# A change to a kernel

A Trainium2 kernel in Tile. Each change is traced through the code before it is run; then its result is given, and at the end why.

## The inputs

From the reference program:

~~~python
D_MODEL = 2048
BATCH = 1
SEQ = 256
DEPTH = 1
DEC_BATCH = 1
DEC_SEQ = 512
PAST_LEN = 128
H_A = 8
DK_A = 128
DV_A = 128
W_A = H_A * DV_A
CONV_DIM = 2 * H_A * DK_A + H_A * DV_A
KCONV = 5
CHUNK = 64
H_B = 8
Q_LORA = 1536
KV_LORA = 512
D_NOPE = 128
D_ROPE = 64
DV_B = 128
W_B = H_B * DV_B
Q_BLOCK = 128
ROPE_THETA = 10000.0
EPS = 1e-6
IN_SPLITS = (CONV_DIM, W_A, H_A, H_A, H_A, H_A, Q_LORA, KV_LORA, D_ROPE, W_B, D_MODEL, D_MODEL)
N_IN = sum(IN_SPLITS)
kernel_name = 'hybrid_gdn_mla_gated_encoder'
_drawn_inputs = setup_inputs
def setup_inputs(seed: int = 0) -> dict:
    key = jax.random.key(seed)
    ks = jax.random.split(key, 24)
    nrm = lambda k, shape, fan: jax.random.normal(k, shape, jnp.float32) * (fan ** -0.5)
    gain = lambda k, shape: 1.0 + 0.02 * jax.random.normal(k, shape, jnp.float32)
    def dt_bias(k):
        dt = jnp.exp(jax.random.uniform(k, (DEPTH, H_A), jnp.float32) * (math.log(0.1) - math.log(0.001)) + math.log(0.001))
        return dt + jnp.log(-jnp.expm1(-dt))
    def a_log(k):
        return jnp.log(jax.random.uniform(k, (DEPTH, H_A), jnp.float32, 1.0, 16.0))
    return {
        'x_prompt': jax.random.normal(ks[0], (BATCH, SEQ, D_MODEL), jnp.float32),
        'x_sample': jax.random.normal(ks[1], (DEC_BATCH, DEC_SEQ, D_MODEL), jnp.float32),
        'norm_in': gain(ks[2], (DEPTH, D_MODEL)),
        'w_in': nrm(ks[3], (DEPTH, D_MODEL, N_IN), D_MODEL),
        'conv_w': nrm(ks[4], (DEPTH, KCONV, CONV_DIM), KCONV),
        'a_log_f': a_log(ks[5]),
        'dt_bias_f': dt_bias(ks[6]),
        'a_log_b': a_log(ks[7]),
        'dt_bias_b': dt_bias(ks[8]),
        'o_norm_a': gain(ks[9], (DEPTH, DV_A)),
        'q_a_norm': gain(ks[10], (DEPTH, Q_LORA)),
        'w_q_b': nrm(ks[11], (DEPTH, Q_LORA, H_B * (D_NOPE + D_ROPE)), Q_LORA),
        'kv_a_norm': gain(ks[12], (DEPTH, KV_LORA)),
        'w_kv_b': nrm(ks[13], (DEPTH, KV_LORA, H_B * (D_NOPE + DV_B)), KV_LORA),
        'w_pa': nrm(ks[14], (DEPTH, W_A, D_MODEL), W_A),
        'w_pb': nrm(ks[15], (DEPTH, W_B, D_MODEL), W_B),
        'w_out': nrm(ks[16], (DEPTH, D_MODEL, D_MODEL), D_MODEL),
        'norm_f': gain(ks[17], (D_MODEL,)),
    }
def setup_inputs(seed=0):
    import zlib
    import numpy as np
    out = dict(_drawn_inputs(seed))
    spreads = {}
    factors = {'norm_in': 5.514, 'o_norm_a': 28.193, 'q_a_norm': 8.0, 'kv_a_norm': 8.0, 'norm_f': 7.974}
    for name, (base, spread) in spreads.items():
        noise = np.random.default_rng([zlib.crc32(name.encode()), seed]).standard_normal(out[name].shape)
        drawn = base * np.exp(spread * noise) if base else spread * noise
        out[name] = __import__('jax').numpy.asarray(drawn.astype(out[name].dtype))
    for name, factor in factors.items():
        out[name] = (out[name] * factor).astype(out[name].dtype)
    return out
~~~

## The kernel

This version passes the check below. Parts that the changes do not touch are left out, as marked.

~~~python
from contextlib import ExitStack
import numpy as np
import concourse.bass as bass
import concourse.tile as tile
from concourse import mybir
F32 = mybir.dt.float32
F32R = mybir.dt.float32r
AF = mybir.ActivationFunctionType
ALU = mybir.AluOpType
AX = mybir.AxisListType
PSUM = bass.MemoryType.PSUM
DRAM = bass.MemoryType.DRAM
P = 128
T = 768
NS = 512
D = 2048
KT = D // P
H = 8
NCH = T // P
SEQS = ((0, 1, 2, 3), (4, 5))
EPS = 1e-6
HALVES = ((0, 512), (512, 256))
HT = T // 2
CW = 512
WAIT = 2300.0
STEP = 3000.0
PACE = 46000.0
# ... lines 28 to 41 stand in the diff
        self.tc, self.nc, self.a = tc, tc.nc, a
        self.es = ExitStack()
        self.lo_turn = 0
        self.clock = 0.0
        self.tasks = []
        self.count = 0
        self.last_pe = None
        self.heads_on = False
        self.nosync = mybir.DependencyInfo(mybir.DependencyClass.NoSync, mybir.DependencyReason.DATA)
    def pin(self, ins, cost):
        if self.last_pe is not None:
# ... lines 53 to 58 stand in the diff
        self.pin(ins, 2.5 + (max(n, 2 * m) if rhs.dtype == F32R else 4 * max(n, m)) / 2.4)
    def tr(self, out, in_, identity):
        self.pin(self.nc.tensor.transpose(out, in_, identity), 110)
    def spawn(self, gen, wait=0.0):
        self.count += 1
        self.tasks.append((self.clock + wait, self.count, gen))
    def step_tasks(self, force=False):
# ... lines 66 to 73 left out
        try:
            w = next(t[2])
            self.tasks.append((self.clock + w, t[1], t[2]))
# ... lines 77 to 79 left out
    def run(self, main):
        for want in main:
            while self.step_tasks():
# ... lines 83 to 86 left out
    def pool(self, name, bufs=1, space=None, es=None, side=None):
        kw = {k: v for k, v in (("space", space), ("side", side)) if v is not None}
        if space is None:
            kw["reuse_waits"] = "tile"
        return (es or self.es).enter_context(self.tc.tile_pool(name=name, bufs=bufs, **kw))
    def apsum(self):
        return self.aux.tile([P, 512], F32, name="aps", tag="a")
    def evt(self):
        return self.ev.tile([P, T], F32, name="evt", tag="ev", bufs=3)
    def setup(self):
# ... lines 97 to 101 left out
        self.gin, self.gq, self.gkv, self.ona = cols[:, 0:16], cols[:, 16:28], cols[:, 28:32], cols[:, 32:33]
        self.convw = cols[:, 33:153].rearrange("p (t k) -> p t k", k=5)
        self.nf = cols[:, 153:169]
        self.ngin = c.tile([P, KT], F32, name="ngin")
# ... lines 106 to 112 left out
        self.lat_d = self.dram.tile([16, P, T], F32, name="lat_d")
# ... lines 114 to 134 left out
    def weights7(self, src):
        nc = self.nc
        raw = self.wp.tile([P, CW], F32, name="wraw", tag="wraw", bufs=3)
        nc.sync.dma_start(raw, src)
        raw = raw.rearrange("p (b c) -> p b c", b=4)
        out = []
        hi, lo = (self.wp.tile([P, CW], F32R, name=n, tag=n, bufs=3).rearrange("p (b c) -> p b c", b=4) for n in ("whi", "wlo"))
        nc.scalar.copy(hi[:, 1:], raw[:, 1:])
        nc.vector.tensor_tensor(lo[:, 1:], raw[:, 1:], hi[:, 1:].bitcast(F32), op=ALU.subtract)
        thi, tlo = (self.wq.tile([P, 4, P], F32R, name=n, bufs=2) for n in ("Thi", "Tlo"))
        t = self.scratch()
        tt = lambda o, x, y: nc.vector.tensor_tensor(o, x, y, op=ALU.subtract)
        tt(t[:, 1], raw[:, 0], raw[:, 1])
        tt(t[:, 2], raw[:, 3], raw[:, 0])
        tt(t[:, 0], raw[:, 3], t[:, 1])
        tt(t[:, 3], raw[:, 2], t[:, 0])
        nc.scalar.copy(thi, t)
        nc.gpsimd.tensor_tensor(tlo, t, thi.bitcast(F32), op=ALU.subtract)
        return (hi, lo), (thi, tlo)
    def seven(self, done, ahead):
        nc = self.nc
        n = len(self.sx)
        ps = [self.seven_ps.tile([P, 512], F32, name=f"P{i}")[:, :HT] for i in range(7)]
        for j in range(n):
            ahead()
            w = self.w7.pop(0)
            for p, (g, b, x) in zip(ps, self.SEVEN):
                hi, lo = w[g]
                xh, xl = self.sx[j][x]
                for i, (wt, xt) in enumerate(((hi, xh), (lo, xh), (hi, xl))):
                    self.mm(p, wt[:, b], xt, start=(j == 0 and i == 0), stop=(j == n - 1 and i == 2))
                    yield
            if j in self.after:
                self.after[j]()
        f = [self.feature() for _ in range(2)]
        f11, f21, f12, f22 = f[0][:, :HT], f[0][:, HT:T], f[1][:, :HT], f[1][:, HT:T]
        add = lambda eng, out, a, b: eng.tensor_tensor(out, a, b, op=ALU.add)
        s15 = self.pair()
        s1, s5 = s15[:, 0], s15[:, 1]
        nc.scalar.copy(s1, ps[0])
        add(nc.vector, f11, ps[1], s1)
        add(nc.vector, f12, ps[2], s1)
        add(nc.vector, f22, ps[3], f12)
        nc.scalar.copy(s5, ps[4])
        add(nc.vector, f21, ps[5], f22)
        add(nc.vector, f12, ps[6], f12)
        add(nc.gpsimd, f22, f22, s5)
        add(nc.gpsimd, f12, f12, s5)
        def finish():
            yield 4000
            for i in range(2):
# ... lines 186 to 191 stand in the diff
        for j in range(n):
            xa, xb = (sp.tile([P, T], F32, name=s, bufs=2) for s in ("xa", "xb"))
# ... lines 194 to 224 stand in the diff
        nc.vector.reciprocal(r, r)
        yield 24000
        for c0, m in ((0, 4), (4, 2)):
            bp = self.aux1.tile([P, 512], F32, name="bp")
            for n in range(c0, c0 + m):
                self.mm(bp[:, (n - c0) * P:(n - c0 + 1) * P], r[:, n:n + 1].broadcast_to([P, P]), self.ident, start=True, stop=True)
# ... lines 231 to 234 left out
        cv = self.pool("cv", es=self.ses)
        self.pad = cv.tile([P, 776], F32, name="pad")
        nc.gpsimd.memset(self.pad, 0.0)
    def phase0(self, pairs):
        nc, a = self.nc, self.a
        n = KT // 2
        self.wp = self.pool("wp")
        self.xa = self.pool("xa", es=self.xes, side="right")
        es = ExitStack()
        sp = self.pool("sx", es=es, side="right")
        two = lambda pool, sh, name: tuple(pool.tile(sh, F32R, name=name + x) for x in "hl")
        A = [two(self.xa, [P, HT], f"A{j}") for j in range(n)]
        B = [two(self.xa, [P, 2, HT], f"B{j}") for j in range(n)]
        S = {j: two(self.xa if j < 2 else sp, [P, 4, HT], f"S{j}") for j in list(range(2)) + list(reversed(range(2, n)))}
        self.sxt = [(A[j], B[j], S[j]) for j in range(n)]
        self.sx = []
        for j in range(n):
            d = {"A11": A[j], "A12": tuple(t[:, 0] for t in B[j]), "A22": tuple(t[:, 1] for t in B[j])}
            d.update({s: tuple(t[:, i] for t in S[j]) for i, s in enumerate(("S1", "S2", "S4", "S3"))})
            self.sx.append(d)
        self.wq = self.pool("wq", es=es)
        self.scratch = lambda: self.wq.tile([P, 4, P], F32, name="T", bufs=2)
        self.seven_ps = self.pool("p7", 1, PSUM, es)
        self.aux1 = self.pool("aux1", 1, PSUM, es)
        self.w7 = []
        steps = iter([(i, j) for i, _ in pairs for j in range(n)])
# ... lines 261 to 270 stand in the diff
                prepare()
        def ahead():
            prepare()
            if next(combos, 1) is not None:
                self.startup_done()
        def opened():
            self.startup_done = lambda: None
            ses.close()
# ... lines 279 to 282 left out
            self.sq = self.pool("sq", es=es)
            self.pair = lambda: self.sq.tile([P, 2, HT], F32, name="s15")
            self.feature = lambda: self.sq.tile([P, 776], F32, name="f", bufs=3)
            self.acc = self.sq.tile([P, T], F32, name="acc")
            self.vcol, self.qcol = (self.const.tile([P, NCH], F32, name=n) for n in ("vcol", "qcol"))
            self.one = self.const.tile([P, 1], F32, name="one")
            nc.gpsimd.memset(self.one, 1.0)
# ... lines 290 to 295 stand in the diff
        for i, done in pairs:
# ... lines 297 to 303 stand in the diff
        self.work_pools()
        self.setup2()
        self.xs = []
        for k in range(KT):
            j = k % n
            t1, t2 = (A[j], self.C[j]) if k < n else tuple(tuple(t[:, i] for t in B[j]) for i in range(2))
            self.xs.append([(0, HT) + t1, (512, HT) + t2])
    def rest_of_x(self, k0, S):
        for k in (k0, k0 + 1):
            raw = self.pad[:, 388 * (k % 2):388 * (k % 2) + HT]
            self.nc.sync.dma_start(raw, self.a["xT"][k][:, HT:])
            hi, lo = (t[:, k % 4] for t in S[k // 4])
            self.halves(hi, lo, raw, self.gin[:, k:k + 1])
            self.C.append((hi, lo))
    def first_weights(self):
        m = 4 * 96
        self.w0 = [self.weights(self.a["w0"][:, c * m:(c + 1) * m], m) for c in range(2)]
    def weights(self, src, n=CW, eng=None):
        nc = self.nc
        raw = self.wp.tile([P, CW], F32, name="wraw", tag="wraw", bufs=3)
        nc.sync.dma_start(raw[:, :n], src)
        hi = self.wp.tile([P, CW], F32R, name="whi", tag="whi", bufs=3)
        lo = self.wp.tile([P, CW], F32R, name="wlo", tag="wlo", bufs=3)
        nc.scalar.copy(hi[:, :n], raw[:, :n])
        if eng is None:
            eng = nc.gpsimd if self.lo_turn % 3 or self.heads_on else nc.vector
# ... lines 330 to 332 left out
    def project(self, src, nkt, xs, m=P, chunks=None):
        ps = self.main.tile([P, 1024], F32, name="ps", tag="ps")
        per = CW // P
        for c0 in range(0, nkt, per):
            hi, lo = chunks[c0 // per] if chunks and c0 // per < len(chunks) else self.weights(src[:, c0 * m:(c0 + per) * m], per * m)
# ... lines 338 to 348 left out
    def halves(self, dst_h, dst_l, src, g=None, eng=None):
        nc = self.nc
        if g is None:
            nc.scalar.copy(dst_h, src)
            (eng or nc.vector).tensor_tensor(dst_l, src, dst_h.bitcast(F32), op=ALU.subtract)
        else:
            nc.scalar.activation(dst_h, src, AF.Copy, scale=g)
            nc.vector.scalar_tensor_tensor(dst_l, src, g, dst_h.bitcast(F32), op0=ALU.mult, op1=ALU.subtract)
    def three(self, ps, lhs, rhs, ls, rs, start, stop):
        for i, (l, r) in enumerate(((0, 0), (0, 1), (1, 0))):
            self.mm(ps, lhs[l][ls], rhs[r][rs], start=(start and i == 0), stop=(stop and i == 2))
    def parts(self, t):
        return [(o, n, t[0][:, o:o + n], t[1][:, o:o + n]) for o, n in HALVES]
    def rows(self, col, out):
# ... lines 363 to 376 left out
    def gates(self, ps):
# ... lines 378 to 401 left out
        nc.vector.tensor_tensor(u, u, d, op=ALU.subtract)
        nc.vector.scalar_tensor_tensor(av, av, 0.0, u, op0=ALU.max, op1=ALU.add)
# ... lines 404 to 407 left out
        nc.vector.tensor_tensor(self.glo, gcol, self.ghi.bitcast(F32), op=ALU.subtract)
# ... lines 409 to 411 left out
        for i, m in enumerate((self.mUI, self.mLI, self.SL, self.SU, self.ones, self.ones)):
            o = (i % 2) * 8
            self.mm(cv[:, i], m, gcol[:, :, o:o + 8], start=True, stop=True)
# ... lines 415 to 417 left out
    def conv(self, ct, f):
        nc, pad, w = self.nc, self.pad, self.convw
        for t, n in ((0, NS), (NS, T - NS)):
            c = t + 2 + 4 * (t >= NS)
            nc.vector.tensor_tensor(pad[:, c:c + n], f[:, t:t + n], self.rstd[:, t:t + n], op=ALU.mult)
        yield 2000
# ... lines 424 to 430 stand in the diff
        nc.sync.dma_start(self.qkv_d[ct][:, NS:T], f[:, NS + 4:T + 4])
    def gdn_setup(self):
        nc, gp = self.nc, self.gp
        self.X = [gp.tile([P, NCH, P], F32, name=f"X{d}") for d in range(2)]
# ... lines 435 to 438 left out
    def gdn(self):
        nc, gp, heads, last = self.nc, self.gp, self.heads, -PACE
        for h in range(H):
            heads.append(dict(h=h, prev=heads[-1] if h else None, merged=0, left=4))
        self.spawn(self.gdn_ahead())
        for h, s in enumerate(heads):
            while h > 1 and not heads[h - 2].get("chained"):
                yield 500
            kq = s["kq"] = gp.tile([P, 2, T], F32, name="kq", bufs=2)
            for i, t in enumerate((8 + h, h)):
                nc.sync.dma_start(kq[:, i, :], self.qkv_d[t])
            yield 4000
            while not s.get("decayed") or self.clock < last + PACE or (h and not heads[h - 1].get("placed")):
                yield 500
            last = self.clock
            yield from self.gdn_front(s)
# ... lines 455 to 462 left out
    def gdn_inverse(self, s):
        gp = self.gp
        R = yield from self.gdn_blocks(s)
# ... lines 466 to 482 left out
    def gdn_decays(self, s):
        nc, gp, h = self.nc, self.gp, s["h"]
        E = s["E"] = gp.tile([P, 2, NCH, P], F32, name="E", bufs=3)
        for d in range(2):
            mask = self.minc[d].unsqueeze(1).broadcast_to([P, 3, P])
            for g0 in (0, 3):
                parts = []
# ... lines 490 to 508 left out
        for c0, n, ps in self.tposed(kT):
# ... lines 510 to 540 left out
        for c0, n, ps in self.tposed(s["kq"][:, 1, :]):
# ... lines 542 to 553 left out
        for c0, n, ps in self.tposed(vT):
            nc.vector.tensor_tensor(vs[:, c0:c0 + n, :], ps, sk[:, 0, c0:c0 + n].unsqueeze(2).broadcast_to([P, n, P]), op=ALU.mult)
        s["valued"] = True
    def gdn_blocks(self, s):
        nc, gp = self.nc, self.gp
        U, X, W, V = s["U"], self.X, self.W, self.V
# ... lines 560 to 563 left out
        rows = [slice(32 * b, 32 * b + 32) for b in range(4)]
# ... lines 565 to 583 left out
    def gdn_place(self, s, R):
        nc, X, W = self.nc, self.X, self.W
        cols = [R[:, :, 0:24].rearrange("p a (g d n) -> p d n a g", g=2, d=2)[:, d] for d in range(2)]
        for b in range(4):
            r = slice(32 * b, 32 * b + 32)
            o = 32 * (b % 2)
            dst = [X[1][r, :, r]] + [W[0][r, :, o:o + 32]] * (b < 3)
            for d, t in zip((1, 0), dst):
                nc.scalar.copy(t.rearrange("p n (a g) -> p n a g", g=2), cols[d][r])
            dst = [X[0][r, :, r]] + [W[1][r, :, o:o + 32]] * (b > 0)
            for d, t in zip((0, 1), dst):
                nc.vector.transpose(t, cols[d][r])
    def gdn_merge(self, s, d):
        nc, gp, U, X, W = self.nc, self.gp, s["U"][:, d], self.X[d], self.W[d]
        src = lambda p: slice(64 * p + 32 * d, 64 * p + 32 * d + 32)
        dst = lambda p: slice(64 * p + 32 * (1 - d), 64 * p + 32 * (1 - d) + 32)
        wc = slice(32 * d, 32 * d + 32)
        q1 = self.apsum()
        qs = s["q1s"]
        for p in range(2):
            A, B = src(p), dst(p)
            for n in range(NCH):
                self.mm(q1[B, 32 * n:32 * n + 32], U[A, n, B], W[A, n, wc], start=True, stop=True, tile_position=(A.start, B.start))
        for p in range(2):
            B = dst(p)
# ... lines 609 to 611 left out
        for p in range(2):
            A, B = src(p), dst(p)
# ... lines 614 to 617 left out
        for p in range(2):
            A, B = src(p), dst(p)
# ... lines 620 to 623 left out
        A, B = slice(64 * d, 64 * d + 64), slice(64 * (1 - d), 64 * (1 - d) + 64)
# ... lines 625 to 639 left out
    def gdn_chain(self, s, q, d):
        nc, gp, h, o = self.nc, self.gp, s["h"], s["E"][:, d]
        chunks = SEQS[q] if d == 0 else SEQS[q][::-1]
        S = None
        for step, n in enumerate(chunks):
            first, last = step == 0, step == len(chunks) - 1
# ... lines 646 to 669 left out
            if not last:
# ... lines 671 to 675 left out
                S = new
# ... lines 677 to 685 left out
    def gdn_end(self, s):
# ... lines 687 to 693 left out
        for n in range(NCH):
            nc.scalar.activation(junk, o[0][:, n, :], AF.Square, scale=rq[:, n:n + 1], accum_out=so[:, n:n + 1])
        nc.scalar.activation(so, so, AF.Sqrt, bias=self.eps, scale=1.0 / P)
        f = gp.tile([P, NCH], F32, name="f", bufs=2)
# ... lines 698 to 703 left out
        oa = self.evt()
        for c0, n, ps in self.tposed(o[0].rearrange("p n c -> p (n c)")):
            w = slice(c0 * P, (c0 + n) * P)
            nc.vector.scalar_tensor_tensor(oa[:, w], ps.rearrange("p n c -> p (n c)"), self.ona, sga[:, w], op0=ALU.mult, op1=ALU.mult)
        nc.sync.dma_start(self.oa_d[s["h"]], oa)
    def done(self, t):
        nc = self.nc
        first, dst, func = next(x for x in ((72, self.smb_d, AF.Sigmoid), (56, self.sma_d, AF.Sigmoid), (48, self.sgb_d, AF.Silu),
                                            (32, self.lat_d, None), (24, self.sga_d, AF.Silu), (0, None, None)) if t >= x[0])
        def plain(f):
            f = f[:, :T]
            if func is not None:
                nc.vector.tensor_tensor(f, f, self.rstd, op=ALU.mult)
                nc.scalar.activation(f, f, func)
            nc.sync.dma_start(dst[t - first], f)
# ... lines 719 to 725 stand in the diff
                nc.gpsimd.tensor_tensor(acc, acc, f, op=ALU.add)
            if t in (43, 47):
                yield 12000
                while not self.rooted:
                    yield 1000
# ... lines 731 to 736 stand in the diff
        raws = []
        for i in list(ids) + [None] * 2:
            if i is not None:
                t = self.evt()
                nc.sync.dma_start(t, self.lat_d[i])
                raws.append((i, t))
            if i is None or len(raws) > 2:
                i, t = raws.pop(0)
                hi, lo = place(i)
                self.halves(hi, lo, t, gain[:, i - ids[0]:i - ids[0] + 1])
                self.lat[i] = (hi, lo)
            yield 3500 if i < 12 else 0
    def park(self, i):
        return self.lp.tile([P, T], F32R, name=f"L{i}", tag=f"L{i}")
    def phase1(self):
# ... lines 752 to 755 left out
        yield from self.phase0([(i, (self.done(t), self.done(t + 1))) for i, t in enumerate(PAIRS)])
        self.ges = ExitStack()
        self.gt = self.pool("gt", es=self.ges)
        ps = yield from self.project(a["w0"], KT, self.xs, 96, chunks=self.w0)
# ... lines 760 to 783 left out
    def phase2(self):
# ... lines 785 to 788 left out
        self.lat = {}
        self.kvn = self.qn = self.kdone = False
        drams = lambda name, n, sh: [self.dram.tile(sh, F32, name=f"{name}{i}") for i in range(n)]
        self.kn_d, self.qn_d = drams("kn_d", H, [P, T]), drams("qn_d", H, [P, T])
        self.v_d, self.qr_d = drams("v_d", H, [P, NCH, P]), drams("qr_d", 4, [P, T])
# ... lines 794 to 798 left out
        def q():
            yield from self.latents(range(12), self.gq, lambda i: tuple(cp.tile([P, T], F32R, name=f"c{x}{i}") for x in "hl"))
# ... lines 801 to 818 left out
        for j in range(4):
            acc = [self.main.tile([P, 1024], F32, name="ps", tag="ps"), self.apsum()]
# ... lines 821 to 844 left out
        for j in range(4):
            ps = yield from self.project(a["w_qr"][j], 12, xs)
            raw = self.evt()
# ... lines 848 to 850 left out
        for h in range(H):
            ps = yield from self.project(a["w_qn"][h], 12, xs)
            out(ps, self.rstd, self.qn_d[h])
            if h == 3:
                self.spawn(self.early())
            if h == 6:
                yield lambda: len(self.heads) == H and all(s.get("done") for s in self.heads)
# ... lines 858 to 864 left out
    def load(self, to, i, src, place, name):
        raw = self.evt()
        self.nc.sync.dma_start(raw, src)
        if place is None:
            t = tuple(self.ap.tile([P, T], F32R, name=name + x) for x in "hl")
        else:
            t = (self.park(place), self.park(place + 1))
        self.halves(t[0], t[1], raw, eng=self.nc.gpsimd)
        to[i] = t
    def early(self):
        self.ob_d = self.dram.tile([H, P, T], F32, name="ob_d")
        self.q, self.k, self.qpe = {}, {}, {}
        for to, i, src, place, name in ((self.k, -1, self.kr_d, 0, "kpe"), (self.q, 0, self.qn_d[0], 2, "qn"),
                                        (self.k, 0, self.kn_d[0], 4, "kn"), (self.qpe, 0, self.qr_d[0], 6, "qpe")):
            self.load(to, i, src, place, name)
            yield 4000
    def attention(self):
        nc, a = self.nc, self.a
        ap = self.ap
        sc = float(192) ** -0.5
        q, k, v, qpe, ob = self.q, self.k, {}, self.qpe, {}
        kpe = k[-1]
        def loads(h):
            self.load(q, h, self.qn_d[h], 2 if h % 2 == 0 else None, "qn")
            yield 3000
            self.load(k, h, self.kn_d[h], 4 if h % 2 == 0 else None, "kn")
            yield 3000
            if h % 2 == 0:
                self.load(qpe, h // 2, self.qr_d[h // 2], 6 if h % 4 == 0 else None, "qpe")
        def two(name, sh, bufs):
            return tuple(ap.tile(sh, F32R, name=name + x, bufs=bufs) for x in "hl")
        units = [(h, t0, n, b0) for h in range(H) for t0, n, b0 in ((0, 512, 0), (0, 512, 2), (512, 256, 0))]
        full = slice(0, P)
        def scores(u):
            h, t0, n, b0 = u["u"]
            rows, keys = slice(64 * (h % 2), 64 * (h % 2) + 64), slice(t0, t0 + n)
            u["pr"] = []
            for i in range(2):
                qs = slice(t0 + (b0 + i) * P, t0 + (b0 + i + 1) * P)
                s = self.apsum()[:, :n]
                self.three(s, q[h], k[h], (full, qs), (full, keys), True, False)
                self.three(s, qpe[h // 2], kpe, (rows, qs), (rows, keys), False, True)
                m = ap.tile([P, 1], F32, name="m", bufs=4)
                nc.vector.reduce_max(m, s, axis=AX.X)
                nc.vector.tensor_scalar(m, m, -sc, None, op0=ALU.mult)
                pr = ap.tile([P, 512], F32, name="pr", bufs=6)
                z = ap.tile([P, 1], F32, name="z", bufs=4)
                nc.scalar.activation(pr[:, :n], s, AF.Exp, bias=m, scale=sc, accum_out=z)
                nc.vector.reciprocal(z, z)
# ... lines 914 to 917 left out
                u["pr"].append(pr)
                yield PAUSE
        def transposes(u):
            h, t0, n, b0 = u["u"]
            u["p"] = two("pt", [P, 4, 256], 2)
            for i, pr in enumerate(u["pr"]):
# ... lines 924 to 926 left out
                hi, lo = (t[:, :n // P, i * P:(i + 1) * P] for t in u["p"])
                self.halves(hi, lo, pt[:, :n].rearrange("p (c q) -> p c q", q=P))
                yield PAUSE
        def product(u):
            h, t0, n, b0 = u["u"]
            po = self.apsum()
            for c in range(n // P):
                for i, (l, r) in enumerate(((0, 0), (0, 1), (1, 0))):
                    self.mm(po[:, :256], v[h][l][:, t0 // P + c, :], u["p"][r][:, c, :], start=(c == 0 and i == 0), stop=(c == n // P - 1 and i == 2))
            w = slice(t0 + b0 * P, t0 + b0 * P + 256)
            nc.vector.tensor_tensor(ob[h][:, w], po[:, :256], ob[h][:, w], op=ALU.mult)
            if t0:
                nc.sync.dma_start(self.ob_d[h], ob.pop(h))
            yield PAUSE
        us = [dict(u=u) for u in units]
        for t in range(len(us) + 3):
            if t < len(us):
                h = t // 3
                if t % 3 == 0 and h + 1 < H:
                    self.spawn(loads(h + 1))
                if t % 3 == 1:
                    raw = ap.tile([P, NCH, P], F32, name="rawv")
                    nc.sync.dma_start(raw, self.v_d[h])
                    v[h] = two("v", [P, NCH, P], 2)
                    self.halves(v[h][0], v[h][1], raw, eng=nc.gpsimd)
                    ob[h] = ap.tile([P, T], F32, name="ob", bufs=2)
                    nc.sync.dma_start(ob[h], self.sgb_d[h])
                while not (h in q and h in k and h // 2 in qpe):
                    yield 300
                yield from scores(us[t])
            if 0 <= t - 2 < len(us):
                yield from transposes(us[t - 2])
            if t > 2:
                yield from product(us[t - 3])
        self.aes.close()
        self.les2.close()
        self.attended = True
    def load_halves(self, src, es, name, side=None):
        pool = self.pool(name, es=es, side=side)
        out = []
        for h in range(H):
            raw = self.evt()
            self.nc.sync.dma_start(raw, src[h])
            hi = pool.tile([P, T], F32R, name=f"{name}h{h}")
            lo = pool.tile([P, T], F32R, name=f"{name}l{h}")
            self.halves(hi, lo, raw)
            out.append(self.parts((hi, lo)))
        return out
    def phase3(self):
# ... lines 976 to 978 left out
        self.ap = self.pool("ap", es=self.aes, side="right")
        self.attended = False
        self.spawn(self.attention())
        tp = self.pool("tp", es=self.oes)
        for f in range(16):
            g = tp.tile([P, T], F32, name="g", bufs=2)
            nc.sync.dma_start(g, self.sma_d[f])
            ps = yield from self.project(a["w_pa"][f], 8, self.oa)
            nc.vector.tensor_tensor(g, ps[:, :T], g, op=ALU.mult)
            nc.sync.dma_start(pa_d[f], g)
            if f == LAST:
                yield lambda: self.attended
                op = self.pool("ob", es=bes, side="right")
                ob = [self.operands(op, h) for h in range(4)]
                tp2 = self.pool("tp2", es=tes, side="right")
                def heads():
                    yield 6000
# ... lines 996 to 1003 stand in the diff
                prepare = self.preparer([(a["w_pb7"][j], i) for j in range(8) for i in range(4)])
                prepare()
                prepare()
        self.oes.close()
        self.pes.close()
        ses = ExitStack()
        self.seven_ps = self.pool("p7", 1, PSUM, ses)
        self.feature = self.evt
        self.pair = lambda: tp2.tile([P, 2, HT], F32, name="s15")
        self.after = {}
        self.sx = [self.places(*t) for t in ob]
        mx = self.pool("mx")
        m, raws, sx = [None] * 8, [], [None] * 8
        m_d = self.dram.tile([8, P, HT], F32, name="m_d")
        def mixed(j, i, g, pa):
            def done(f):
                x = raws[j][i]
                nc.vector.tensor_tensor(g, f, g, op=ALU.mult)
                nc.vector.tensor_tensor(x, g, pa, op=ALU.add)
                if i == 0:
                    nc.sync.dma_start(m_d[j], x[:, HT:])
                elif j < 2:
                    yield 2000
                    yield from here(j)
                return
                yield
            return done
        def here(j):
            h = j - 2
            lo = [mx.tile([P, T], F32R, name=f"mX{i}{j}", tag=f"R{i}{j - 1}") for i in range(2)]
            if j < 2:
                hi = [mx.tile([P, T], F32R, name=f"mH{i}{j}") for i in range(2)]
            else:
                hi = [op.tile([P, T], F32R, name=f"mH{i}{j}", tag=f"X{i}{h}" if h < 4 else f"H{i}{h - 4}") for i in range(2)]
            m[j] = lo, hi, (mx if j < 2 else op if h < 4 else np_).tile([P, 2, 3, HT], F32R, name=f"mS{j}", tag=f"S{h}")
            sx[j] = self.places(*m[j])
            return self.combine(raws[j], *m[j])
        for j in range(8):
            raws.append([mx.tile([P, T], F32, name=f"R{i}{j}") if j < 7 else op.tile([P, T], F32, name=f"R{i}7", tag=f"H{i}2") for i in range(2)])
            tiles = [tp2.tile([P, T], F32, name=n, bufs=2) for n in ("g", "pa") * 2]
            srcs = [d[f] for f in (j, j + 8) for d in (self.smb_d, pa_d)]
            loads = iter(zip(tiles, srcs))
            def ahead(n=iter(range(4))):
                prepare()
                for _ in range((0, 1, 1, 2)[next(n)]):
                    nc.sync.dma_start(*next(loads))
            if j == 7:
                self.after = {h: (lambda h=h: self.spawn(here(h + 2))) for h in range(2)}
            yield from self.seven([mixed(j, i, *tiles[2 * i:2 * i + 2]) for i in range(2)], ahead)
        prepare = self.preparer([(a["w_out7"][j], i) for j in range(7) for i in range(8)])
        prepare()
        prepare()
        while self.tasks:
            self.step_tasks(True)
        tes.close()
        np_ = self.pool("np", es=tes, side="right")
        turn = iter(range(99))
        self.scratch = lambda: op.tile([P, 4, P], F32, name="T", tag=f"H{next(turn) % 2}3")
        self.after = {h: (lambda p=p: self.spawn(here(p))) for h, p in ((0, 5), (2, 6), (4, 7))}
        self.spawn(here(4))
        y_d = self.dram.tile([14, P, T], F32, name="y_d")
        acc = self.rstd
        self.pair = lambda: np_.tile([P, 2, HT], F32, name="s15")
        def added(f, xs):
            def done(t):
# ... lines 1069 to 1081 left out
        def last_weights(c, hi, lo):
            raw = self.wp.tile([P, CW], F32, name="wraw", tag="wraw", bufs=3)
# ... lines 1084 to 1098 left out
        for j in range(7):
            xs = []
            def ahead(n=iter(range(8))):
                prepare()
                for i in [next(n) - 6]:
                    if i >= 0:
                        xs.append(op.tile([P, T], F32, name=f"x{i}", tag=f"H{i}2"))
                        nc.sync.dma_start(xs[i], a["xT"][2 * j + i])
# ... lines 1107 to 1126 left out
        def rest_of_m():
            rs = []
            for j in range(10):
                if j < 8:
                    raw = self.evt()[:, :HT]
# ... lines 1132 to 1138 left out
        halves = [(m[k % 8][1][k // 8], m[k % 8][0][k // 8]) for k in range(KT)]
        def end(n, ps, y):
            w = slice(n * P, n * P + P)
            sp = bank()[:, 0:1]
# ... lines 1143 to 1153 left out
            for i, (f, k, t) in enumerate(yT):
                eng = nc.gpsimd if i > 2 else nc.vector
# ... lines 1156 to 1159 left out
        for n in range(NCH):
# ... lines 1161 to 1164 left out
            for k in range(KT):
                self.three(ps, halves[k], ws[k // 2], (full, w), (full, slice((k % 2) * 256, (k % 2) * 256 + 256)), k == 0, k == KT - 1)
                yield
            self.spawn(end(n, ps, y), 2600 if n < 1 else 300)
        while self.tasks:
# ... lines 1170 to 1172 left out
    def preparer(self, steps):
        steps = iter(steps)
        def prepare():
            for src, i in [next(steps, (None, 0))]:
                if src is not None:
                    self.w7.append(self.weights7(src[:, i * CW:(i + 1) * CW]))
        return prepare
    def operands(self, pool, j):
        X, Hi = ([pool.tile([P, T], F32R, name=f"{n}{i}{j}") for i in range(2)] for n in "XH")
        return X, Hi, pool.tile([P, 2, 3, HT], F32R, name=f"S{j}")
    def places(self, X, Hi, S):
        two = lambda i, o: (Hi[i][:, o:o + HT], X[i][:, o:o + HT])
        d = {"A11": two(0, 0), "S3": two(0, HT), "A12": two(1, 0), "A22": two(1, HT)}
        d.update({n: (S[:, 0, i], S[:, 1, i]) for i, n in enumerate(("S1", "S2", "S4"))})
        return d
    def combine(self, raw, X, Hi, S):
        nc = self.nc
# ... lines 1190 to 1210 stand in the diff
        yield from self.phase2()
        yield from self.phase3()
    def emit(self):
        with self.es:
# ... lines 1215 to 1227 left out
def host(inp):
    g = {k: np.asarray(v) for k, v in inp.items()}
    x = np.concatenate([g["x_sample"][0], g["x_prompt"][0]], axis=0)
    a = {"x": x, "xT": np.ascontiguousarray(x.T).reshape(KT, P, T)}
# ... lines 1232 to 1281 left out
~~~

## The check

Each version is built for the chip and then run in the instruction-level simulator with its race detector on. The run must end, and the outputs must be finite and agree with the reference within bounds. A version can fail by a data race, a semaphore race, a deadlock, NaN or inf, wrong values, a read of memory that it has not written, or a refusal by the build. The simulator fills memory that was never written with NaN and refuses most reads of bytes that still belong to an earlier tile. Tile gives a tile its slot at its first write; tiles of one tag take their slots in the order in which the code first writes them, while other ready work may be reordered; a deadlock over slots is found when the kernel is built.

## Change 1, to the kernel above

~~~diff
--- before.py
+++ after.py
@@ -28,14 +28,14 @@
 PAUSE = 1000.0
 LAST = 12
 OTHERS = range(80, 88)
+FIRST = 6
 def order():
     conv, lat = list(range(0, 24, 2)), list(range(32, 48, 2))
     silu, rest = [24, 26, 28, 30, 48, 50, 52, 54], list(range(56, OTHERS[0], 2))
-    out = lat[:3]
-    lat = lat[3:] + silu
+    out, between = lat[:FIRST], lat[FIRST:] + silu + rest
     for c in conv:
-        out += [c, lat.pop(0)]
-    return out + lat + rest
+        out += [c, between.pop(0)]
+    return out + between
 PAIRS = order()
 class Layer:
     def __init__(self, tc, a):
@@ -53,6 +53,8 @@
             pass
         self.last_pe = ins.ins.name
         self.clock += cost
+    def here_on(self, ins):
+        self.tc.add_manual_dep(ins.ins, self.last_pe, self.nosync, reason="order")
     def mm(self, out, lhsT, rhs, start, stop, **kw):
         ins = self.nc.tensor.matmul(out, lhsT, rhs, start=start, stop=stop, **kw)
         n, m = rhs.free_size(), lhsT.free_size()
@@ -186,6 +188,25 @@
                 yield from done[i](f[i])
                 yield 1000
         self.spawn(finish())
+    def ordinary(self, done, ahead):
+        nc = self.nc
+        n = KT // 2
+        ps = [self.seven_ps.tile([P, 512], F32, name=f"P{i}")[:, :HT] for i in range(4)]
+        for j in range(n):
+            ahead()
+            w = [t.rearrange("p (b c) -> p b c", b=4) for t in self.w7.pop(0)]
+            A, B, S = self.sxt[j]
+            for k, parts in enumerate(((A, [t[:, 3] for t in S]), tuple([t[:, i] for t in B] for i in range(2)))):
+                for t, x in enumerate(parts):
+                    for f, b in enumerate(((1, 0), (2, 3))[k]):
+                        for i, (l, r) in enumerate(((0, 0), (1, 0), (0, 1))):
+                            self.mm(ps[2 * f + t], w[l][:, b], x[r], start=(j == k == i == 0), stop=(j == n - 1 and k == 1 and i == 2))
+                        yield
+        for i in range(2):
+            f = self.sp.tile([P, T], F32, name="xb", bufs=2)
+            nc.scalar.copy(f[:, :HT], ps[2 * i])
+            nc.vector.tensor_copy(f[:, HT:], ps[2 * i + 1])
+            done[i](f)
     def combos(self, sp):
         nc, a = self.nc, self.a
         n = KT // 2
@@ -194,31 +215,46 @@
             ga, gb = self.gin[:, j:j + 1], self.gin[:, j + n:j + n + 1]
             nc.sync.dma_start(xa, a["xT"][j])
             nc.sync.dma_start(xb, a["xT"][j + n])
-            S = [sp.tile([P, HT], F32, name=f"S{i}") for i in range(3)]
+            St = sp.tile([P, 2, HT], F32, name="St", bufs=2)
             a11, a21, a12, a22 = xa[:, :HT], xa[:, HT:], xb[:, :HT], xb[:, HT:]
             A, B, Sj = self.sxt[j]
             stt = lambda o, x, g, y, op: nc.vector.scalar_tensor_tensor(o, x, g, y, op0=ALU.mult, op1=op)
             self.halves(A[0], A[1], a11, ga)
+            self.halves(Sj[0][:, 3], Sj[1][:, 3], a21, ga)
             nc.scalar.activation(xb, xb, AF.Copy, scale=gb)
-            stt(S[0], a21, ga, a22, ALU.add)
-            nc.gpsimd.tensor_tensor(a21, a11, a21, op=ALU.subtract)
-            stt(S[1], a11, self.ngin[:, j:j + 1], S[0], ALU.add)
             self.halves(B[0], B[1], xb.rearrange("p (b c) -> p b c", b=2))
-            nc.vector.tensor_tensor(S[2], a12, S[1], op=ALU.subtract)
-            self.halves(Sj[0][:, 1], Sj[1][:, 1], S[1], eng=nc.gpsimd)
-            self.halves(Sj[0][:, 3], Sj[1][:, 3], a21, ga)
-            self.halves(Sj[0][:, 0], Sj[1][:, 0], S[0], eng=nc.gpsimd)
-            self.halves(Sj[0][:, 2], Sj[1][:, 2], S[2], eng=nc.gpsimd)
+            stt(St[:, 0], a21, ga, a22, ALU.add)
+            stt(St[:, 1], a11, self.ngin[:, j:j + 1], St[:, 0], ALU.add)
+            self.halves(Sj[0][:, :2], Sj[1][:, :2], St, eng=nc.gpsimd)
+            nc.vector.tensor_tensor(a12, a12, St[:, 1], op=ALU.subtract)
+            self.halves(Sj[0][:, 2], Sj[1][:, 2], a12)
             yield
+        for j in range(n):
+            xa = sp.tile([P, T], F32, name="xa", bufs=2)
+            nc.sync.dma_start(xa, a["xT"][j])
+            nc.gpsimd.tensor_tensor(xa[:, HT:], xa[:, :HT], xa[:, HT:], op=ALU.subtract)
+            hi, lo = (t[:, 3] for t in self.sxt[j][2])
+            self.halves(hi, lo, xa[:, HT:], self.gin[:, j:j + 1])
+            yield
+    def first_squares(self):
+        for i in range(2):
+            f = self.feature()[:, :T]
+            self.nc.sync.dma_start(f, self.lat_d[i])
+            yield 4000
+            if i:
+                self.nc.scalar.activation(f, f, AF.Square)
+                self.nc.gpsimd.tensor_tensor(self.acc, self.acc, f, op=ALU.add)
+            else:
+                self.nc.scalar.activation(self.acc, f, AF.Square)
     def sums(self):
         nc, a = self.nc, self.a
         r2 = self.tq.tile([P, NCH, 4], F32, name="rcol2")
         for n in range(NCH):
             for i in range(4):
                 xt = self.tq.tile([P, 512], F32, name="xtok", bufs=2)
-                nc.sync.dma_start(xt, a["x"][n * P:(n + 1) * P, i * 512:(i + 1) * 512])
+                self.here_on(nc.sync.dma_start(xt, a["x"][n * P:(n + 1) * P, i * 512:(i + 1) * 512]))
                 nc.scalar.activation(xt, xt, AF.Square, accum_out=r2[:, n, i:i + 1])
-                yield 2000
+                yield 3300
         r = self.rcol
         nc.vector.reduce_sum(r, r2, axis=AX.X)
         nc.scalar.activation(r, r, AF.Sqrt, bias=self.eps, scale=1.0 / D)
@@ -261,10 +297,11 @@
         def prepare():
             for i, j in [next(steps, (None, None))]:
                 if i is not None:
-                    self.w7.append(self.weights7(a["w_in7"][i][:, j * CW:(j + 1) * CW]))
+                    self.w7.append((self.weights7 if i else self.weights)(a["w_in7"][i][:, j * CW:(j + 1) * CW]))
         prepare()
         ses = ExitStack()
-        combos = self.combos(self.pool("sp", es=ses))
+        self.sp = self.pool("sp", es=ses)
+        combos = self.combos(self.sp)
         for k in range(2):
             next(combos)
             if k == 0:
@@ -290,6 +327,7 @@
             self.rooted = False
             self.tes, self.ses = ExitStack(), es
             self.tq = self.pool("tq", es=self.tes)
+            self.spawn(self.first_squares())
             self.spawn(self.sums(), 3000)
         self.startup_done = opened
         self.after = {}
@@ -297,7 +335,7 @@
             if i == pairs[-1][0]:
                 self.after = {j: (lambda j=j: self.rest_of_x(2 * j - 4, S)) for j in range(2, 6)}
                 self.after[6] = lambda: self.first_weights()
-            yield from self.seven(done, ahead)
+            yield from (self.seven if i else self.ordinary)(done, ahead)
         while self.tasks:
             self.step_tasks(True)
         es.close()
@@ -424,7 +462,7 @@
         acc = f[:, :772]
         nc.vector.tensor_scalar(acc, pad[:, 0:772], w[:, ct, 0:1], None, op0=ALU.mult)
         for k in range(1, 5):
-            yield 1500
+            yield 2000
             nc.vector.scalar_tensor_tensor(acc, pad[:, k:k + 772], w[:, ct, k:k + 1], acc, op0=ALU.mult, op1=ALU.add)
         nc.scalar.activation(acc, acc, AF.Silu)
         nc.sync.dma_start(self.qkv_d[ct][:, 0:NS], f[:, 0:NS])
@@ -719,7 +757,7 @@
             if dst is not self.lat_d:
                 return
             acc = self.acc
-            if t in (32, 44):
+            if t == 44:
                 nc.scalar.activation(acc, f, AF.Square)
             else:
                 nc.scalar.activation(f, f, AF.Square)
@@ -731,6 +769,8 @@
                 ps = self.aux1.tile([P, 512], F32, name="bp")
                 self.latent_norm(ps, acc, *((1536, self.qcol) if t == 43 else (512, self.vcol)))
                 yield 3000
+        if t - PAIRS[0] in (0, 1):
+            return lambda f: nc.sync.dma_start(dst[t - first], f)
         return (lambda f: self.conv(t, f)) if dst is None else plain
     def latents(self, ids, gain, place):
         nc = self.nc
@@ -996,8 +1036,8 @@
                     for h, t in enumerate(ob):
                         raw = [tp2.tile([P, T], F32, name=n, bufs=2) for n in ("g", "pa")]
                         for i in range(2):
-                            nc.sync.dma_start(raw[i], self.ob_d[h + 4 * i])
-                        yield 1500
+                            self.here_on(nc.sync.dma_start(raw[i], self.ob_d[h + 4 * i]))
+                        yield 2000
                         yield from self.combine(raw, *t)
                 self.spawn(heads())
                 self.scratch = lambda: tp2.tile([P, 4, P], F32, name="T", bufs=2)
@@ -1190,21 +1230,22 @@
         xa, xb = raw
         t = self.evt().rearrange("p (b c) -> p b c", b=2)
         a11, a21, a12, a22 = xa[:, :HT], xa[:, HT:], xb[:, :HT], xb[:, HT:]
-        tt = lambda eng, o, x, y, op=ALU.subtract: eng.tensor_tensor(o, x, y, op=op)
+        tt = lambda eng, o, x, y, op=ALU.subtract: self.here_on(eng.tensor_tensor(o, x, y, op=op))
+        copy = lambda o, x: self.here_on(nc.scalar.copy(o, x))
         tt(nc.vector, t[:, 0], a21, a22, ALU.add)
         tt(nc.vector, t[:, 1], t[:, 0], a11)
-        nc.scalar.copy(Hi[1], xb)
+        copy(Hi[1], xb)
         tt(nc.gpsimd, a21, a11, a21)
-        yield 1500
-        nc.scalar.copy(S[:, 0, :2], t)
+        yield 2000
+        copy(S[:, 0, :2], t)
         tt(nc.gpsimd, X[1], xb, Hi[1].bitcast(F32))
-        yield 1500
+        yield 2000
         tt(nc.vector, S[:, 1, :2], t, S[:, 0, :2].bitcast(F32))
-        nc.scalar.copy(Hi[0], xa)
+        copy(Hi[0], xa)
         tt(nc.vector, a12, a12, t[:, 1])
-        yield 1500
+        yield 2000
         tt(nc.vector, X[0], xa, Hi[0].bitcast(F32))
-        nc.scalar.copy(S[:, 0, 2], a12)
+        copy(S[:, 0, 2], a12)
         tt(nc.vector, S[:, 1, 2], a12, S[:, 0, 2].bitcast(F32))
     def whole(self):
         yield from self.phase1()
~~~

### Trace

1. Hunks in order.
- `order()`: six latent pairs first, then convolution pairs alternating with the rest.
- `here_on`: adds a NoSync edge from an instruction to `last_pe`.
- `ordinary`: plain product for pair 0, PSUM tags P0 to P3, output in `sp` tag "xb".
- `combos`: a21 goes into slot 3 of S first; a second loop later puts S3 there; `St` replaces S0 to S2.
- `first_squares`: reads `lat_d[0]` and `lat_d[1]`, fills `acc`.
- `sums`: edges on its DMAs, 2000 becomes 3300.
- `prepare`: plain weights for pair 0.
- `self.sp`; spawn of `first_squares`; `ordinary` chosen for i = 0.
- `conv`: 1500 becomes 2000.
- `plain`: only t == 44 resets `acc`; t = 32, 33 become a bare DMA.
- `heads()`: edges, and 1500 becomes 2000.
- `combine`: edges, and three yields of 1500 become 2000.

2. `order()`. lat is 32..46 (8 entries), so out = 32..42, and between = 44, 46, eight silu entries and twelve rest entries, 22 in all. Twelve convolution trips pop 12, and 10 follow: 6 + 24 + 10 = 40 pairs, each once. PAIRS[0] is 32. The host lines that pack `w_in7` are left out.

3. Is `ordinary` the right product? From `weights7`, `tt(t[:, 1], raw[:, 0], raw[:, 1])` and its fellows give raw = B12, B11, B21, B22. For k = 0 it uses blocks (1, 0) = B11, B12 with a11 and a21; for k = 1 blocks (2, 3) = B21, B22 with a12 and a22. The target `ps[2 * f + t]` matches both. `start=(j == k == i == 0)` fires once per bank and stop at j = 7, k = 1, i = 2. Each P tile has its own bank, so one start does not clear another group's bits. ScalarE and VectorE then read different banks. This part is sound.

4. Is slot 3 overwritten too early? Two `next(combos)` come before the loop. At `ordinary` j = 0..5 `ahead()` runs first-loop j = 2..7; at j = 6 and 7 it rewrites slot 3 of S[0] and S[1], whose matmuls are already issued. In pair 1, trip j rewrites S[j + 2] before its use, up to S[7] at trip 5. Trip 6 exhausts the generator and calls `opened`, before `self.feature()` is needed. The tile dependencies order those overwrites.

5. The new `combos` arithmetic. St0 = a21·g + a22, St1 = St0 − a11·g, then `a12 = a12 - St[:, 1]`, after B has taken xb. These are S1, S2, S4 at indices 0, 1, 2, as `self.sx` names them. Every GpSimd operand is in SBUF. `sp` grows from 16896 to 18432 bytes, under the 15456 + 4096 that `sq` and `xtok` need after `sp` closes.

6. `first_squares` against `acc` and the three "f" slots. One 384-column matmul costs 2.5 + 160 = 162.5, so one j costs 21 × 162.5 = 3412. With C the clock at pair 1, j = 6: the first f is loaded at C, squared into `acc` near C + 4100; the second f is loaded then and added near C + 8200. Pair 1 ends at C + 6825 and takes two more f tiles; the second of them reuses the first slot, already read. The sum for t = 34 starts after C + 10825, so `acc` is written first. No fault there.

7. `sums` now takes 3000 + 24 × 3300 + 24000, about C + 107000. The first reader of `rstd`, conv 0 in pair 6, ends near C + 143000. The square for t = 44 comes near C + 175000, after the t = 43 norm near C + 134000. Both keep their order.

8. `here_on` edges point from a later instruction to a matmul already issued, so issue order satisfies all of them. `last_pe` is set by then. They need `nc.scalar.copy` to return its instruction, which no line shows.

9. `heads()` and its four operands. It begins with `yield 6000`; each head issues its DMAs, yields 2000, then runs `combine` with three yields of 2000. One head takes 8000 where it took 6000. With spawn as zero and no lateness, the last stage of heads 0..3 is issued at 14000, 22000, 30000, 38000; before the change at 12000, 18000, 24000, 30000.

10. When are they read? The spawn stands under `if f == LAST`, with LAST = 12, so f = 13, 14, 15 remain. Each `project` has 8 k-tiles; taking its hidden lines as three products on halves of 512 and 256, one f costs 8 × 3 × (215.8 + 109.2) = 7800. Three cost 23400. Then `self.sx = [self.places(*t) for t in ob]` and `seven` starts, with n = 4. Trip j starts at 23400, 26812, 30225, 33637, and the pair ends at 37050.

11. Does something drain `heads` first? Between the f loop and `seven` come `self.oes.close()`, `self.pes.close()`, pool openings and loads; `while self.tasks:` appears only after all eight pairs. `seven` has no wait on `heads`, and its `ahead()` only prepares weights and issues loads. Before the change 30000 lay 3600 below 33637, so clock spacing alone held the order.

12. Run trip j = 3 of the first pair. Operand 3's `combine` starts at 32000 or later: `copy(Hi[1], xb)`. S[:, 0, :2] and X[1] come at 34000, S[:, 1, :2] and Hi[0] at 36000, X[0] and S[:, :, 2] at 38000. The matmuls from 33637 to 37050 read `A11` = (Hi[0], X[0]) and `S4`, which uses S[:, 0, 2] and S[:, 1, 2]. X[0] has no write at all in code until after the whole pair. A tracker working in code order sees a matmul read with no prior writer, then a write ordered after it. Operand 2 is marginal too: 30000 plus step lateness against 30225.

13. Other `combine` calls. here(7) is spawned after trip 4 of the last product; its last stage lands after about 40 matmuls and trip 7 starts after 42, so it holds narrowly. here(3) first writes tag R12 at about 5412 after here(2)'s start, while here(2) last reads that slot's tile at 6000. Those reads do not depend on here(3), so no cycle shows.

14. Weighing. The startup rewrite and `acc` close on printed lines. The slowed `heads()` does not: by the clock, the first w_pb7 product reads operand 3 before its X[0] and S4 parts are written. No printed wait holds it back. The hidden bodies of `project` and `step_tasks` leave some doubt, as does whether the build reports this as a slot deadlock instead. The forecast is a read of memory never written.

Verdict before the run: it reads memory that it has not written, or goes out of bounds (chance of passing: 14 in 100).

### Result

The version read memory that it had not written, or went out of bounds.

~~~text
RuntimeError: Attempt to read data for sbuf tensor H02_23165 (id: 3552) accessed memory that's potentially conflicting with
  - ptl_23084 (line 935, 
~~~

## Trying a fix

Steps 9 to 12 found this. `H02_23165` is `Hi[0]` of operand 2, first written after `combine`'s second yield. Step 12's marginal operand is thus the first reported; accumulated step lateness is the likely cause. Line 935 is `two`'s `ap.tile`, the earlier owner; the message is cut after it.

~~~diff
--- before.py
+++ after.py
@@ -1038,5 +1038,5 @@
                         for i in range(2):
                             self.here_on(nc.sync.dma_start(raw[i], self.ob_d[h + 4 * i]))
-                        yield 2000
+                        yield 1500
                         yield from self.combine(raw, *t)
                 self.spawn(heads())
@@ -1237,12 +1237,12 @@
         copy(Hi[1], xb)
         tt(nc.gpsimd, a21, a11, a21)
-        yield 2000
+        yield 1500
         copy(S[:, 0, :2], t)
         tt(nc.gpsimd, X[1], xb, Hi[1].bitcast(F32))
-        yield 2000
+        yield 1500
         tt(nc.vector, S[:, 1, :2], t, S[:, 0, :2].bitcast(F32))
         copy(Hi[0], xa)
         tt(nc.vector, a12, a12, t[:, 1])
-        yield 2000
+        yield 1500
         tt(nc.vector, X[0], xa, Hi[0].bitcast(F32))
         copy(S[:, 0, 2], a12)
~~~

Operand 3's last stage returns from 38000 to 30000, before trip 3 at 33637, with the spacing that passed before. The same lines restore the margin of `here(7)` and put `here(2)`'s last read of R12 before `here(3)`'s first write there. All `here_on` edges, the plain first product and the other spacings stay. No space is added. What remains is a later fault that the stopped simulation hid, such as values or a race. Chance of passing: 84 in 100.

The patched version passed the check.

The run confirms that the spacing of 1500 issues the writes before the product reads them; the patched version was not run on a chip. It cures the fault by emission order, not by a wait. Given up is the slower spacing in `heads()` and `combine`. `self.sx = [self.places(*t) for t in ob]` still hands over operands unchecked and could take a flag. The four yields were not tested one by one, and the lateness rests on left-out lines.

## Why change 1 failed

Tile orders accesses in code order, so a matmul emitted before its operand's writer gets no edge from it and reads whatever the bytes hold. The message names only the tile read and an earlier owner of its bytes; that the reader is a matmul of the product follows from the code. Before the change the shorter spacing alone protected the read: operand 2's `Hi[0]` was due at 22500, against 28000 after it. A chip would be harmed (not run): the matmul multiplies leftover bytes.

The trace in hindsight. Steps 9 and 11 decided it, and hold: `heads()` slowed to 8000 a head, with no wait in `seven`. The times of the product in steps 10 and 12 are estimates. Step 14 names operand 3, yet operand 2, which step 12 called "marginal", failed first. By that clock its `Hi[0]` was due at 28000 and trip 2 began at 30225, so the estimate was off by more than 2000; it rested on left-out lines of `project` and `step_tasks`, as step 14 admits.

Step 13's "about 40 matmuls" stands: 6000 / 162.5 is 37, and the spawn and the three waits run on to the next matmul. Its R12 overlap, 5412 against 6000, got through the build of the failing version. The patched version has 4912 against 4500, so its passing says nothing of that overlap. The first result settles that no build deadlock came first, and the startup rewrite of slot 3 passed unchanged.

To carry over. When a change moves the emission times of a spawned generator that fills operands, or of their consumer, check that every write still comes before its first read in code order. A flag or a drain of the tasks guarantees this; clock spacing does so only while its margin holds.
